# A change to a kernel

A Trainium2 kernel in Tile. Each change is traced through the code before it is run; then its result is given, and at the end why.

## The inputs

From the reference program:

~~~python
D_MODEL = 2048
BATCH = 1
SEQ = 256
DEPTH = 1
MIX_W = D_MODEL
DN_HEADS = 8
DN_HEAD_DIM = MIX_W // (2 * DN_HEADS)
DN_W = DN_HEADS * DN_HEAD_DIM
SB_HEADS = 8
SB_HEAD_DIM = MIX_W // (2 * SB_HEADS)
SB_W = SB_HEADS * SB_HEAD_DIM
CONV_K = 4
DN_CHUNK = 64
SB_BLOCK = 128
D_FF = ((8 * D_MODEL // 3 + 255) // 256) * 256
PLE_DIM = 256
RMS_EPS = 1e-6
L2_EPS = 1e-6
IN_SIZES = (DN_W, DN_W, DN_W, DN_W, DN_HEADS, DN_HEADS, SB_W, SB_W, SB_W)
IN_COLS = sum(IN_SIZES)
IN_SPLITS = tuple(int(s) for s in np.cumsum(IN_SIZES)[:-1])
kernel_name = "hybrid_deltanet_stickbreaking_macaron_block"
_drawn_inputs = setup_inputs
def setup_inputs(seed: int = 0) -> dict:
    key = jax.random.key(seed)
    ks = jax.random.split(key, 24)
    f32 = jnp.float32
    nrm = lambda k, shape, fan_in: jax.random.normal(k, shape, f32) * (fan_in ** -0.5)
    gain = lambda k, shape: 1.0 + 0.02 * jax.random.normal(k, shape, f32)
    dt = jnp.exp(jax.random.uniform(ks[20], (DEPTH, DN_HEADS), f32, np.log(1e-3), np.log(1e-1)))
    return {
        "x": jax.random.normal(ks[0], (BATCH, SEQ, D_MODEL), f32),
        "p": jax.random.normal(ks[1], (DEPTH, BATCH, SEQ, PLE_DIM), f32),
        "ffn1_norm": gain(ks[2], (DEPTH, D_MODEL)),
        "ffn1_w_gu": nrm(ks[3], (DEPTH, D_MODEL, 2 * D_FF), D_MODEL),
        "ffn1_w_down": nrm(ks[4], (DEPTH, D_FF, D_MODEL), D_FF),
        "mix_norm": gain(ks[5], (DEPTH, D_MODEL)),
        "w_in": nrm(ks[6], (DEPTH, D_MODEL, IN_COLS), D_MODEL),
        "dn_conv": nrm(ks[7], (DEPTH, CONV_K, 3 * DN_W), CONV_K),
        "dn_a_log": jnp.log(jax.random.uniform(ks[8], (DEPTH, DN_HEADS), f32, 1.0, 16.0)),
        "dn_dt_bias": dt + jnp.log(-jnp.expm1(-dt)),
        "dn_out_norm": gain(ks[9], (DEPTH, DN_HEAD_DIM)),
        "w_out": nrm(ks[10], (DEPTH, MIX_W, D_MODEL), MIX_W),
        "ffn2_norm": gain(ks[11], (DEPTH, D_MODEL)),
        "ffn2_w_gu": nrm(ks[12], (DEPTH, D_MODEL, 2 * D_FF), D_MODEL),
        "ffn2_w_down": nrm(ks[13], (DEPTH, D_FF, D_MODEL), D_FF),
        "ple_norm": gain(ks[14], (DEPTH, D_MODEL)),
        "ple_w_gate": nrm(ks[15], (DEPTH, D_MODEL, D_MODEL), D_MODEL),
        "ple_w_proj": nrm(ks[16], (DEPTH, PLE_DIM, D_MODEL), PLE_DIM),
        "final_norm": gain(ks[17], (D_MODEL,)),
    }
def setup_inputs(seed=0):
    import zlib
    import numpy as np
    out = dict(_drawn_inputs(seed))
    spreads = {}
    factors = {'ffn1_norm': 6.215,
     'mix_norm': 3.966,
     'dn_out_norm': 22.244,
     'ffn2_norm': 22.129,
     'ple_norm': 200.0,
     'final_norm': 22.538,
     'ple_w_gate': 30.872,
     'p': 8.0,
     'ple_w_proj': 8.0}
    for name, (base, spread) in spreads.items():
        noise = np.random.default_rng([zlib.crc32(name.encode()), seed]).standard_normal(out[name].shape)
        drawn = base * np.exp(spread * noise) if base else spread * noise
        out[name] = __import__('jax').numpy.asarray(drawn.astype(out[name].dtype))
    for name, factor in factors.items():
        out[name] = (out[name] * factor).astype(out[name].dtype)
    return out
~~~

## The kernel

This version passes the check below. Parts that the changes do not touch are left out, as marked.

~~~python
from contextlib import ExitStack
import numpy as np
import concourse.bass as bass
import concourse.tile as tile
from concourse import mybir
from concourse._compat import with_exitstack
from concourse.masks import make_identity
F32 = mybir.dt.float32
F32R = mybir.dt.float32r
AF = mybir.ActivationFunctionType
ALU = mybir.AluOpType
AX = mybir.AxisListType
P = 128
T = 256
D = 2048
DFF = 5632
NB = 512
KD = D // P
KF = DFF // P
H = 8
LEAD = 2
PARTS = ((0, 3), (3, 7), (7, 11))
NS = 4
NS_DOWN = tuple(3 if i1 - i0 == 4 else 2 for i0, i1 in PARTS)
W_IN_ORDER = (2, 0, 4, 3, 1, 5, 8, 10, 12, 9, 11, 13, 6, 7)
NS_BEHIND = 2
PLAIN = {"1": 2, "2": 1}
EPS = 1e-6
QSCALE = P ** -0.5
@with_exitstack
def block_kernel(ctx, tc, a, out):
    nc = tc.nc
    PSUM = bass.MemoryType.PSUM
    cp = ctx.enter_context(tc.tile_pool(name="cp", bufs=1))
    wp = ctx.enter_context(tc.tile_pool(name="wp", bufs=1))
    act = ctx.enter_context(tc.tile_pool(name="act", bufs=1))
    sm = ctx.enter_context(tc.tile_pool(name="sm", bufs=1))
    ps = ctx.enter_context(tc.tile_pool(name="ps", bufs=1, space=PSUM))
    def mm_ps(name):
        return ps.tile([P, NB], F32, tag="mm", name=name, bufs=4)
    def mx_ps(name):
        return ps.tile([P, NB], F32, tag="mx", name=name, bufs=4)
    lanes = Lanes(4)
    dr = ctx.enter_context(tc.tile_pool(name="dr", bufs=1, space=bass.MemoryType.DRAM))
    def weight_pair(src, pool=wp, bufs=3, parts=1):
        raw = wp.tile([P, 2, NB], F32, tag="raw", name="raw", bufs=4)
        hi = pool.tile([P, 2, NB], F32R, tag="whi", name="whi", bufs=bufs)
        lo = pool.tile([P, 2, NB], F32R, tag="wlo", name="wlo", bufs=bufs)
        for i in range(parts):
            j = slice(2 * i // parts, 2 * (i + 1) // parts)
            nc.sync.dma_start(out=raw[:, j, :], in_=src[:, j, :])
        for i in range(parts):
            j = slice(2 * i // parts, 2 * (i + 1) // parts)
            nc.scalar.copy(hi[:, j, :], raw[:, j, :])
            nc.vector.tensor_tensor(out=lo[:, j, :], in0=raw[:, j, :], in1=hi[:, j, :], op=ALU.subtract)
        return hi, lo
    order, split, done = [], [], [0, 0]
    def next_weights():
        ahead = max(1, min(LEAD, done[1] // 2))
        while done[0] < len(order):
            kind, src = order[done[0]]
            if kind != "load" and sum(k == kind for k, _ in split) > (ahead if kind == "pair" else 1):
                break
            done[0] += 1
            if kind == "load":
                src()
            elif kind == "sum":
                split.append((kind, next(src.sums)))
            else:
                split.append((kind, weight_pair(src, parts=2 if not done[1] and not split else 1)))
        done[1] += 1
        return split.pop(0)[1]
    def accumulate(outs, xs, nk):
        for g in range(nk // 2):
            whi, wlo = next_weights()
            for j in range(2):
                k = 2 * g + j
                xh, xl = xs(k)
                for t in range(2):
# ... lines 80 to 83 left out
                    nc.tensor.matmul(outs[t], xl[:, c], whi[:, j, :], start=False, stop=sp)
            lanes.step()
    def products(ps_t, t, xs, ws, n):
        for g, (whi, wlo) in enumerate(ws):
            for j in range(2):
                k = 2 * g + j
                xh, xl = xs(k)
                c = slice(t * P, (t + 1) * P)
                nc.tensor.matmul(ps_t, xh[:, c], whi[:, j, n], start=k == 0, stop=False)
                nc.tensor.matmul(ps_t, xh[:, c], wlo[:, j, n], start=False, stop=False)
                nc.tensor.matmul(ps_t, xl[:, c], whi[:, j, n], start=False, stop=k == 2 * len(ws) - 1)
    zero = act.tile([P, NB], F32, tag="junk", name="zero", bufs=1)
# ... lines 96 to 99 left out
    fill = sm.tile([P, 64], F32, tag="fill", name="fill")
    nc.gpsimd.memset(fill, 0.0)
    gains = cp.tile([P, 4, KD], F32, tag="gains", name="gains")
    nc.scalar.dma_start(out=gains, in_=a["gains"])
    h = act.tile([P, 2, D], F32, tag="h", name="h")
    ident = cp.tile([P, P], F32, tag="ident", name="ident")
    make_identity(nc, ident)
    mhalf = cp.tile([P, 2 * H], F32, tag="mhalf", name="mhalf")
    nc.vector.memset(mhalf, -0.5)
    warm = cp.tile([P, 16], F32, tag="warm", name="warm")
    nc.scalar.copy(warm, mhalf)
    def new_nT():
        hi = [act.tile([P, 4, T], F32R, tag="nTh", name="nTh", bufs=4) for _ in range(4)]
        lo = [act.tile([P, 4, T], F32R, tag="nTl", name="nTl", bufs=4) for _ in range(4)]
        return hi, lo
    def picker(hi, lo):
        return lambda k: (hi[k // 4][:, k % 4, :], lo[k // 4][:, k % 4, :])
    def split_scaled(hi, lo, src, gain):
        nc.scalar.activation(hi, src, AF.Copy, scale=gain)
        nc.vector.scalar_tensor_tensor(out=lo, in0=src, scalar=gain, in1=hi.bitcast(F32),
                                       op0=ALU.mult, op1=ALU.subtract)
    def transposed(src, dst=None):
        scr = dr.tile([P, 2, 4, P], F32, tag="scr", name="scr", bufs=2)
        tmp = [act.tile([P, 4, P], F32, tag="nat", name="tb", bufs=4) for _ in range(2)]
# ... lines 124 to 130 left out
        if dst is None:
            dst = [act.tile([P, 4, P], F32, tag="nat", name="tT", bufs=4) for _ in range(2)]
# ... lines 133 to 142 left out
    def norm_block_behind(nT, which, j, tmp):
        hi, lo = nT
        yield
        tT = tmp()
        yield from transposed(lambda t: h[:, t, block(j)], tT)
        for kk in range(4):
            split_scaled(*(n[j][:, kk, :].rearrange("p (t q y) -> p (t q) y", t=2, q=4) for n in (hi, lo)),
                         tT[:, :, :, 32 * kk:32 * kk + 32].rearrange("p t q y -> p (t q) y"),
                         gains[:, which, 4 * j + kk:4 * j + kk + 1])
            if kk == 1:
                yield
    def norm_block(nT, which, j, tmp, new=mx_ps):
        if j < 3:
            lanes.add(0, norm_block_behind(nT, which, j, tmp))
            return
        hi, lo = nT
        for kk in range(2):
            tr = new("tr_n")
# ... lines 161 to 165 left out
            for q in range(2):
                k = 4 * j + 2 * kk + q
                split_scaled(hi[j][:, 2 * kk + q, :], lo[j][:, 2 * kk + q, :],
                             tr[:, q * T:(q + 1) * T], gains[:, which, k:k + 1])
    def sumsq(stat, t, c, col):
        n = c.stop - c.start
        junk = act.tile([P, NB], F32, tag="junk", name="junk", bufs=1)
        nc.scalar.activation(junk[:, 0:n], h[:, t, c], AF.Square, accum_out=stat[:, t, col:col + 1])
    def block(j):
        return slice(j * NB, (j + 1) * NB)
    def new_stat():
        st = sm.tile([P, 2, 5], F32, tag="stat", name="stat", bufs=2)
        nc.vector.memset(st, 0.0)
        return st
    def rstd(stat, t=None):
        st, n = (stat, 2) if t is None else (stat[:, t:t + 1, :], 1)
        r = sm.tile([P, n], F32, tag="rstd", name="rstd", bufs=2)
        nc.vector.tensor_reduce(out=r, in_=st, axis=AX.X, op=ALU.add)
        nc.vector.tensor_scalar(out=r, in0=r, scalar1=1.0 / D, scalar2=EPS, op0=ALU.mult, op1=ALU.add)
        r2 = sm.tile([P, n], F32, tag="rstd2", name="rstd2", bufs=2)
        nc.gpsimd.tensor_tensor(out=r2, in0=r, in1=mhalf[:, 0:n], op=ALU.pow)
        return r2
    current, sides = [None], {}
    class Group:
        def __init__(self, kind, part, src, quarters, ns, bank, nb=0):
            self.kind, self.part, self.src, self.ns, self.nb, self.bank = kind, part, src, ns, nb, bank
            self.quarters, self.raw, self.first = quarters, {}, False
            self.last = part == len(PARTS) - 1
            self.banks = self.follower = None
            self.plain = [(b, g) for b in range(2) for g in range(ns, len(src[0]))]
            if kind == "dn" and nb == 0:
                self.plain.sort(key=lambda x: x[1] >= len(src[0]) - 2)
            elif kind == "behind":
                self.plain.sort(key=lambda x: x[1] // 2)
            self.sums = self.all_sums()
        def new_banks(self):
            new = mx_ps if self.bank else mm_ps
            self.banks = [new(x) for x in (("d0", "d1") * 2 if self.kind == "dn" else ("g0", "g1", "u0", "u1"))]
        def load(self, j, b):
            self.raw[j, b] = raw = current[0].tile([P, NS, NB], F32, tag=self.home[j, b], name="R")[:, 0:self.ns]
            self.queue.dma_start(out=raw, in_=self.quarters[b][j])
        def loads(self, last=None):
            free = [last.home[q] for q in ((0, 1), (1, 0), (1, 1), (0, 0))] if last else ["R0", "R1", "R2", "R3"]
            self.queue = nc.gpsimd if last else nc.sync
            use = (0, 0), (0, 1), (1, 1), (1, 0)
            self.home = dict(zip(use, free))
            return [("load", lambda q=q: self.load(*q)) for q in use]
        def all_sums(self):
            fp = current[0]
            def halved(j, b):
                w = self.raw[j, b]
                hi = fp.tile([P, NS, NB], F32R, tag="shi", name="shi", bufs=2)[:, 0:self.ns]
                lo = fp.tile([P, NS, NB], F32R, tag="slo", name="slo", bufs=2)[:, 0:self.ns]
                keep(nc.scalar.copy(hi, w))
                nc.vector.tensor_tensor(out=lo, in0=w, in1=hi, op=ALU.subtract)
                return hi, lo
            def keep(ins):
                return tc.keep_in_program_order(ins) if self.first == "2" else ins
            def add(x, y):
                keep(nc.vector.tensor_tensor(out=self.raw[x], in0=self.raw[x], in1=self.raw[y], op=ALU.add))
            def add_loaded(x, y):
                if self.first:
                    return add(x, y)
                nc.gpsimd.dma_start(out=self.raw[x], in_=self.quarters[y[1]][y[0]], accum_op=ALU.add)
            for i, q in enumerate(((0, 0), (0, 0), (0, 0), (0, 1), (1, 0), (1, 1), (0, 0))):
                ws = halved(*q)
                if i == 0:
                    add((0, 0), (0, 1))
                    add_loaded((0, 1), (1, 1))
                elif i == 1:
                    add((0, 0), (1, 1))
                elif i == 2:
                    add_loaded((0, 0), (1, 0))
                yield ws
        def product(self, i):
            if i == 0:
                self.new_banks()
            c11, c21, c12, c22 = self.banks
            out = (c21, c12, c21, c21, c11, c12, c21)[i]
            whi, wlo = next_weights()
            if i == 0 and self.first == "2":
                for x in (c11, c22):
                    nc.tensor.matmul(x, sides[self.kind](0, 0)[0], whi[:, 0, :], start=True, stop=True,
                                     skip_group_check=True)
            for g in range(self.ns):
                xh, xl = sides[self.kind](i, g)
                st, sp = i < 2 and g == 0, i < 4 and g == self.ns - 1
                nc.tensor.matmul(out, xh, whi[:, g, :], start=st, stop=False, skip_group_check=True)
                nc.tensor.matmul(out, xh, wlo[:, g, :], start=False, stop=False, skip_group_check=True)
                nc.tensor.matmul(out, xl, whi[:, g, :], start=False, stop=sp, skip_group_check=True)
            if i < 2:
                nc.scalar.copy((c11, c22)[i], out)
            elif i < 4:
                part = act.tile([P, NB], F32, tag="nat", name="part", bufs=4)
                nc.scalar.copy(part, c21)
                x = (c12, c22)[i - 2]
                nc.vector.tensor_tensor(out=x, in0=x, in1=part, op=ALU.subtract)
    def plan(n):
        def sources(name, blk):
            q, pairs = a[name + "q"][blk], a[name][blk]
            return [q[:, :, g, :].rearrange("j p n -> p j n") for g in range(q.shape[2])] + \
                [pairs[g] for g in range(pairs.shape[0])], q
        groups = []
        for p, (i0, i1) in enumerate(PARTS):
            for i in range(i0, i1):
                plain = PLAIN[n]
                if i < plain:
                    src = [([a[f"w_gu{n}0"][2 * i + b][g] for g in range(KD // 2)], None) for b in range(2)]
                else:
                    src = [sources("w_gu" + n, 2 * (i - plain) + b) for b in range(2)]
                groups.append(Group("gu", p, [x[0] for x in src], [x[1] for x in src], NS if i >= plain else 0,
                                    len(groups) % 2))
            for nb in (0, 2):
                src = [sources(f"w_down{n}{p}", nb + b) for b in range(2)]
                groups.append(Group("dn", p, [x[0] for x in src], [x[1] for x in src], NS_DOWN[p], len(groups) % 2, nb))
        if n == "2":
            src = [sources("w_behind", b) for b in range(2)]
            groups.append(Group("behind", len(PARTS), [x[0] for x in src], [x[1] for x in src], NS_BEHIND,
                                len(groups) % 2))
        if n == "1":
            groups[0].plain.sort(key=lambda x: x[1])
        made, carried = [], []
        for i, group in enumerate(groups):
            group.follower = follower = groups[i + 1] if i + 1 < len(groups) else None
            after = groups[i + 2] if i + 2 < len(groups) else None
            n_plain = len(group.plain)
            at, loads, carried = [], {0: carried}, []
            if follower is not None and follower.ns:
                first = 8 if not group.ns else 4 if follower.kind == "behind" else \
                    1 if group.kind == follower.kind else 2
                at = [min(first + j, n_plain - 1) for j in range(7)]
                if not group.ns:
                    follower.first = n
                    loads.setdefault(max(at[0] - 5, 0), []).extend(follower.loads())
                if after is not None and after.ns:
                    *three, last = after.loads(follower)
                    for x, one in zip((4, 5, 6), three):
                        loads.setdefault(at[x], []).append(one)
                    carried = [last]
            todo = []
            for j, (b, g) in enumerate(group.plain):
                todo.append(("plain", (b, g)))
                order.append(("pair", group.src[b][g]))
                if group.kind == "behind" and g == KD // 2 - 1:
                    order.append(("pair", a["w_pp"][b]))
                for x in range(7):
                    if at and at[x] == j:
                        todo.append(("seventh", x))
                        order.append(("sum", follower))
                order.extend(loads.get(j, []))
            made.append((group, todo))
        return made
    ffn_plan = {"1": plan("1")}
    order += [("pair", a["w_in"][blk][g]) for blk in W_IN_ORDER for g in range(KD // 2)]
    order += [("pair", a["w_out"][nb][g]) for nb in range(4) for g in range(KD // 2)]
    ffn_plan["2"] = plan("2")
    order += [("pair", a["w_pg"][2][g]) for g in range(KD // 2)] + [("pair", a["w_pp"][2])]
    order.append(("pair", a["w_pp"][3]))
    def halves(kind, his, los, ns, wait=0):
        for _ in range(wait):
            yield
        fp = current[0]
        sh = fp.tile([P, NS, 2, 2, P], F32R, tag="Sh", name="Sh")
        sl = fp.tile([P, NS, 2, 2, P], F32R, tag="Sl", name="Sl")
        def side(i, g):
            if i in (0, 4, 6):
                k, t = 2 * (g % 2) + (i > 0), i // 6
                c = slice(t * P, (t + 1) * P)
                return his[g // 2][:, k, c], los[g // 2][:, k, c]
            j, t = {1: (1, 1), 2: (0, 0), 3: (0, 1), 5: (1, 0)}[i]
            return sh[:, g, j, t, :], sl[:, g, j, t, :]
        sides[kind] = side
        for g0 in range(0, ns, 2):
            n = min(2, ns - g0)
            hi, lo = his[g0 // 2], los[g0 // 2]
            keep = lambda ins: ins
            if g0 and n == 1:
                keep = tc.keep_in_program_order
                yield
            if n == 2:
                x = fp.tile([P, 2 * NB], F32, tag="sil", name="S")
            else:
                x = act.tile([P, NB], F32, tag="nat", name="S", bufs=4)
            keep(nc.vector.tensor_tensor(out=x, in0=hi[:, 0:2 * n].bitcast(F32).rearrange("p k x -> p (k x)"),
                                         in1=lo[:, 0:2 * n].bitcast(F32).rearrange("p k x -> p (k x)"), op=ALU.add))
            xv = x.rearrange("p (g j t y) -> p g j t y", g=n, j=2, t=2)
            a11, a12, a21, a22 = (xv[:, :, j, t, :] for t in range(2) for j in range(2))
            for o, y, z, op in ((a22, a21, a22, ALU.subtract), (a21, a11, a21, ALU.subtract),
                                (a11, a22, a11, ALU.subtract), (a12, a11, a12, ALU.add)):
                nc.vector.tensor_tensor(out=o, in0=y, in1=z, op=op)
            sx = [y[:, g0:g0 + n].rearrange("p g j t y -> p (g j t y)") for y in (sh, sl)]
            nc.scalar.copy(sx[0], x)
            nc.vector.tensor_tensor(out=sx[1], in0=x, in1=sx[0], op=ALU.subtract)
            yield
    def ffn(n, nT, r, scale, next_norm, stat):
        xs = picker(*nT)
        late = callable(r)
        with tc.tile_pool(name="ffn", bufs=1) as fp:
            hTh, hTl = [], []
            def down_input(u, sil, th, tl, last):
                queue, keep = (nc.sync, lambda x: x) if last else (nc.scalar, tc.keep_in_program_order)
                for t in range(2):
                    nc.vector.scalar_tensor_tensor(out=sil[:, t, :], in0=u[t], scalar=r[:, t:t + 1], in1=sil[:, t, :],
                                                   op0=ALU.mult, op1=ALU.mult)
                yield
                tb = fp.tile([P, 4, 2, P], F32, tag="tT", name="tb")
                for t in range(2):
                    nc.vector.transpose(tb[:, :, t].rearrange("p c (j x) -> p c j x", j=4),
                                        sil[:, t, :].rearrange("p (j c x) -> p c j x", j=4, c=4))
                if not last:
                    yield
                scr = dr.tile([P, 4, 2, P], F32, tag="scr2", name="scr2", bufs=2)
                for q in range(4):
                    keep(queue.dma_start(out=scr[:, q].rearrange("(c x) t i -> x c (t i)", c=4),
                                         in_=tb[32 * q:32 * q + 32].rearrange("x c t i -> x c (t i)")))
                for _ in range(2 if last else 4):
                    yield
                tT = fp.tile([P, 4, 2, P], F32, tag="tT", name="tT")
                keep(nc.sync.dma_start(out=tT, in_=scr))
                for _ in range(last or 6):
                    yield
                for t in range(2):
                    hi, lo = (x[:, :, t * P:(t + 1) * P].rearrange("p j (q y) -> p q j y", q=4) for x in (th, tl))
                    tv = tT[:, :, t].rearrange("p q (j y) -> p q j y", j=4)
                    keep(nc.scalar.copy(hi, tv))
                    keep(nc.vector.tensor_tensor(out=lo, in0=tv, in1=hi, op=ALU.subtract))
            def gated(g):
                sil = fp.tile([P, 2, NB], F32, tag="sil", name="sil")
                for t in range(2):
                    nc.scalar.activation(sil[:, t, :], g[t], AF.Silu, scale=r[:, t:t + 1])
                return sil
            nxt = None
            current[0] = fp
            lanes.add(1, halves("gu", *nT, NS, 6 if late else 0))
            for group, todo in ffn_plan[n]:
                if group.kind == "behind":
                    break
                dn = group.kind == "dn"
                i0 = PARTS[group.part][0]
                if dn and group.nb and not group.last:
                    lanes.add(1, halves("gu", *nT, NS))
                elif dn and group.nb and group.follower:
                    lanes.add(1, halves("behind", *nxt, NS_BEHIND, 4))
                elif not dn and group.follower.kind == "dn":
                    lanes.add(1, halves("dn", hTh[i0:], hTl[i0:], NS_DOWN[group.part]))
                if dn and group.last and nxt is None:
                    nxt = new_nT()
                if group.banks is None:
                    group.new_banks()
                for kind, one in todo:
                    if kind == "seventh":
                        group.follower.product(one)
                        continue
                    b, g = one
                    whi, wlo = next_weights()
                    for j in range(2):
                        k = 2 * g + j
                        xh, xl = picker(hTh, hTl)(2 * PARTS[group.part][0] * 2 + k) if dn else xs(k)
                        st, sp = not group.ns and k == 0, k == 2 * len(group.src[b]) - 1
                        for t in range(2):
                            c = slice(t * P, (t + 1) * P)
                            out = group.banks[2 * b + t]
                            nc.tensor.matmul(out, xh[:, c], whi[:, j, :], start=st, stop=False, skip_group_check=True)
                            nc.tensor.matmul(out, xh[:, c], wlo[:, j, :], start=False, stop=False, skip_group_check=True)
                            nc.tensor.matmul(out, xl[:, c], whi[:, j, :], start=False, stop=sp, skip_group_check=True)
                    lanes.step()
                    if g < len(group.src[b]) - 1:
                        continue
                    outs = group.banks[2 * b:2 * b + 2]
                    if dn:
                        nb = group.nb + b
                        for t in range(2):
                            hb = h[:, t, block(nb)]
                            nc.vector.scalar_tensor_tensor(out=hb, in0=outs[t], scalar=scale, in1=hb,
                                                           op0=ALU.mult, op1=ALU.add)
                            if group.last:
                                sumsq(stat, t, block(nb), nb)
                        if group.last:
                            norm_block(nxt, next_norm, nb, lambda: fp.tile([P, 2, 4, P], F32, tag="tT", name="tT"),
                                       mm_ps if group.follower or n == "2" else mx_ps)
                            lanes.advance(0)
                    elif b == 0:
                        if not late:
                            sil = gated(outs)
                    else:
                        if late:
                            r = r()
                            sil = gated(group.banks[0:2])
                            late = False
                        th = fp.tile([P, 4, T], F32R, tag="hTh", name="hTh", bufs=max(i1 - i0 for i0, i1 in PARTS))
                        tl = fp.tile([P, 4, T], F32R, tag="hTl", name="hTl", bufs=max(i1 - i0 for i0, i1 in PARTS))
                        hTh.append(th)
                        hTl.append(tl)
                        i0, i1 = PARTS[group.part]
                        last = (3 if i1 - i0 == 4 else 2) if len(hTh) == i1 else 0
                        gen = down_input(outs, sil, th, tl, last)
                        next(gen)
                        lanes.finish(0)
                        lanes.add(0, gen)
                        if last:
                            lanes.advance(0)
        return nxt
    nT = new_nT()
    def load_x(k0):
        xp = act.tile([P, 2, T], F32, tag="nat", name="xT", bufs=4)
        if k0 == 0:
            nc.sync.dma_start(out=xp[:, 0, :], in_=a["xT"][:, 0, :])
            nc.scalar.dma_start(out=xp[:, 1, :], in_=a["xT"][:, 1, :])
        else:
            nc.sync.dma_start(out=xp, in_=a["xT"][:, k0:k0 + 2, :])
        for k in (k0, k0 + 1):
            split_scaled(nT[0][k // 4][:, k % 4, :], nT[1][k // 4][:, k % 4, :], xp[:, k - k0, :],
                         gains[:, 0, k:k + 1])
    stat = new_stat()
# ... lines 480 to 494 left out
    load_x(0)
    lanes.add(0, first_loads())
    def r1():
        lanes.drain()
        return r_first[0]
    stat2 = new_stat()
    nT = ffn("1", nT, r1, 0.5, 1, stat2)
    stat = stat2
    r = rstd(stat)
    stat = new_stat()
    nT = mixer(tc, nc, a, act, mm_ps, mx_ps, accumulate, picker, new_nT, norm_block, sumsq, block, lanes, transposed,
               nT, r, h, stat, ident, mhalf)
    r = rstd(stat)
    stat = new_stat()
    nT = ffn("2", nT, r, 0.5, 3, stat)
    r = rstd(stat)
    with tc.tile_pool(name="fin", bufs=1) as fp:
        fg = fp.tile([P, D], F32, tag="fg", name="fg")
        nc.scalar.dma_start(out=fg, in_=a["final_norm"].broadcast_to([P, D]))
        ph = fp.tile([P, 2, T], F32R, tag="ph", name="ph")
        pl = fp.tile([P, 2, T], F32R, tag="pl", name="pl")
        def split_p():
            pT = act.tile([P, 2, T], F32, tag="nat", name="pT", bufs=4)
            nc.sync.dma_start(out=pT, in_=a["pT"])
            for _ in range(3):
                yield
            nc.scalar.copy(ph, pT)
            nc.vector.tensor_tensor(out=pl, in0=pT, in1=ph, op=ALU.subtract)
        lanes.add(2, split_p())
        stat = new_stat()
        hf = fp.tile([P, 2, D], F32, tag="hf", name="hf")
        xs = picker(*nT)
        def gated(e, gt, c, t, col):
            n = c.stop - c.start
            s = act.tile([P, NB], F32, tag="nat", name="sg", bufs=4)[:, 0:n]
            nc.scalar.activation(s, gt, AF.Sigmoid, scale=r[:, t:t + 1])
            nc.vector.tensor_tensor(out=s, in0=e, in1=s, op=ALU.mult)
            nc.vector.tensor_tensor(out=h[:, t, c], in0=h[:, t, c], in1=s, op=ALU.add)
            sumsq(stat, t, c, col)
            nc.vector.tensor_tensor(out=hf[:, t, c], in0=h[:, t, c], in1=fg[:, c], op=ALU.mult)
        def embed(new):
            e = [new("e") for _ in range(2)]
            accumulate(e, lambda k: (ph[:, k, :], pl[:, k, :]), 2)
            return e
        group, todo = ffn_plan["2"][-1]
        for _, (nb, g) in todo:
            whi, wlo = next_weights()
            for j in range(2):
                k = 2 * g + j
                xh, xl = xs(k)
                for t in range(2):
                    c = slice(t * P, (t + 1) * P)
                    gt, sp = group.banks[2 * nb + t], k == KD - 1
                    nc.tensor.matmul(gt, xh[:, c], whi[:, j, :], start=False, stop=False, skip_group_check=True)
                    nc.tensor.matmul(gt, xh[:, c], wlo[:, j, :], start=False, stop=False, skip_group_check=True)
                    nc.tensor.matmul(gt, xl[:, c], whi[:, j, :], start=False, stop=sp, skip_group_check=True)
            lanes.step()
            if g == KD // 2 - 1:
                e = embed(mm_ps)
                for t in range(2):
                    gated(e[t], group.banks[2 * nb + t], block(nb), t, nb)
        gt = [mm_ps("gt") for _ in range(2)]
        accumulate(gt, xs, KD)
        e = embed(mx_ps)
        for t in range(2):
            gated(e[t], gt[t], block(2), t, 2)
        e = embed(mx_ps)
        ws = [weight_pair(a["w_pg"][3][g], fp, KD // 2) for g in range(KD // 2)]
        for t in range(2):
            n = NB >> t
            for i in range(NB // n):
                gt = mm_ps("gt")[:, 0:n]
                products(gt, t, xs, ws, slice(i * n, (i + 1) * n))
                gated(e[t][:, i * n:(i + 1) * n], gt, slice(3 * NB + i * n, 3 * NB + (i + 1) * n), t, 3 + i)
            rt = rstd(stat, t)
            for j in range(4):
                c = slice(j * NB, (j + 1) * NB)
                if j == 0:
                    nc.scalar.activation(hf[:, t, c], hf[:, t, c], AF.Copy, scale=rt)
                else:
                    nc.vector.tensor_scalar(out=hf[:, t, c], in0=hf[:, t, c], scalar1=rt, scalar2=None, op0=ALU.mult)
                queue = nc.sync if j % 2 else nc.scalar
                queue.dma_start(out=out[t * P:(t + 1) * P, c], in_=hf[:, t, c])
class Lanes:
    def __init__(self, n):
        self.q = [[] for _ in range(n)]
    def add(self, lane, gen):
        self.q[lane].append(gen)
    def advance(self, lane):
        if self.q[lane]:
            try:
                next(self.q[lane][0])
            except StopIteration:
                self.q[lane].pop(0)
    def step(self):
        for lane in range(len(self.q)):
            self.advance(lane)
    def finish(self, lane):
        while self.q[lane]:
            self.advance(lane)
    def drain(self):
        while any(self.q):
            self.step()
def mixer(tc, nc, a, act, mm_ps, mx_ps, accumulate, picker, new_nT, norm_block, sumsq, block, lanes, transposed,
          nT, r, h, stat, ident, mhalf):
    xs = picker(*nT)
    C64 = P // 2
    CONV, CHAIN, STICK, SYSTEM = 0, 1, 2, 3
    blocks = list(W_IN_ORDER)
    with tc.tile_pool(name="mix", bufs=1) as mp, \
            tc.tile_pool(name="dram", bufs=1, space=bass.MemoryType.DRAM) as dp:
        one = mp.tile([P, 1], F32, tag="one", name="one")
        nc.gpsimd.memset(one, 1.0)
        tri = mp.tile([P, P], F32, tag="tri", name="tri")
        nc.gpsimd.memset(tri, 1.0)
        nc.gpsimd.affine_select(out=tri, in_=tri, pattern=[[1, P]], compare_op=ALU.is_ge, fill=0.0,
                                base=0, channel_multiplier=-1)
        nc.gpsimd.memset(tri[0:C64, C64:P], 0.0)
        conv = mp.tile([P, 3 * H, 4], F32, tag="conv", name="conv")
        nc.scalar.dma_start(out=conv, in_=a["conv"])
        onorm = mp.tile([P, P], F32, tag="onorm", name="onorm")
        nc.scalar.dma_start(out=onorm, in_=a["dn_out_norm"].broadcast_to([P, P]))
        alog = mp.tile([P, H], F32, tag="alog", name="alog")
        nc.scalar.dma_start(out=alog, in_=a["a_log"].broadcast_to([P, H]))
        dtb = mp.tile([P, H], F32, tag="dtb", name="dtb")
        nc.scalar.dma_start(out=dtb, in_=a["dt_bias"].broadcast_to([P, H]))
        Z = mp.tile([P, H, P], F32, tag="Z", name="Z")
        nc.gpsimd.memset(Z, 0.0)
        X = mp.tile([P, H, C64], F32, tag="X", name="X")
        nc.gpsimd.memset(X, 0.0)
        def natural(blk):
            assert blk == blocks.pop(0)
            o = [mm_ps("pj") for _ in range(2)]
            accumulate(o, xs, KD)
            return o
        def to_sbuf(o, dst=None):
            res = []
            for t in range(2):
                s = dst[t] if dst else act.tile([P, NB], F32, tag="nat", name="nat", bufs=4)
                nc.scalar.activation(s, o[t], AF.Copy, scale=r[:, t:t + 1])
                res.append(s)
            return res
        def transpose_pair(nat, pr):
            tr = mx_ps("tr_p")
            for q in range(2):
                for t in range(2):
                    nc.tensor.transpose(tr[:, q * T + t * P:q * T + (t + 1) * P],
                                        nat[t][:, (2 * pr + q) * P:(2 * pr + q + 1) * P], ident)
            return tr
        def transpose4(name, src):
            tr = mx_ps(name)
            for c in range(4):
                nc.tensor.transpose(tr[:, c * P:(c + 1) * P], src(c), ident)
            return tr
        def bc(x):
            return x.rearrange("p (c o) -> p c o", o=1).broadcast_to([P, 4, P])
        def v3(x):
            return x.rearrange("p (c e) -> p c e", c=4)
        def s2(name):
            return mp.tile([P, NB], F32, tag="s2", name=name, bufs=4)
        def w4(name, dt=F32):
            return mp.tile([P, 4 * T], dt, tag="w4", name=name, bufs=6)
        def small(name):
            return mp.tile([P, 2, H], F32, tag=name, name=name)
        xa, beta, nbeta, g, tmp = small("xa"), small("beta"), small("nbeta"), small("g"), small("tmp")
        sB, eG, eT = small("sB"), small("eG"), small("eT")
        cs = mp.tile([P, 3, 2, H], F32, tag="cs", name="cs")
        gc, g1, g2 = cs[:, 0], cs[:, 1], cs[:, 2]
        decayed = []
        def decay_and_beta():
            wab = mp.tile([P, KD, 16], F32, tag="sol", name="wabr")
# ... lines 666 to 668 left out
            wpads = [mp.tile([P, 4, P], F32R, tag="s2", name="wpad", bufs=4) for _ in range(2)]
# ... lines 670 to 692 left out
            ab = mp.tile([P, 2, 16], F32, tag="ab", name="ab")
# ... lines 694 to 703 left out
            ea = mp.tile([P, H], F32, tag="ea", name="ea")
# ... lines 705 to 714 left out
            nc.tensor.matmul(cs_ps[:, 0:16], tri, gflat, start=True, stop=True)
            nc.tensor.matmul(cs_ps[:, 16:32], one[0:C64].broadcast_to([C64, P]), gflat[0:C64], start=True, stop=True)
            cs2_ps = mx_ps("cs2")
            nc.tensor.matmul(cs2_ps[:, 0:16], one[C64:P].broadcast_to([C64, P]), gflat[C64:P], start=True, stop=True)
            csf = cs.rearrange("p c t h -> p (c t h)")
            nc.vector.tensor_copy(csf[:, 0:32], cs_ps[:, 0:32])
# ... lines 721 to 730 left out
        fill = mp.tile([P, 88], F32, tag="fill", name="fill")
        nc.gpsimd.memset(fill, 0.0)
        knq = [[mp.tile([P, 4, 2, P], F32, tag="kq", name="knq", bufs=4) for _ in range(2)] for _ in range(2)]
        kdec = [mp.tile([P, NB], F32, tag="kd", name="kdec", bufs=2) for _ in range(2)]
        vn_ = [w4("v").rearrange("p (t x) -> p t x", t=2) for _ in range(2)]
        rq = [mp.tile([P, 8], F32, tag="rq", name="rq", bufs=2) for _ in range(2)]
        ready = [0, 0]
        def rnorm(tr, ss, t):
            for c in range(4):
                junk = act.tile([P, NB], F32, tag="junk", name="junk", bufs=1)
                nc.scalar.activation(junk[:, 0:P], tr[:, c * P:(c + 1) * P], AF.Square,
                                     accum_out=ss[:, t * 4 + c:t * 4 + c + 1])
        def inv_sqrt(ss, dst):
            nc.vector.tensor_scalar(out=dst, in0=ss, scalar1=EPS, scalar2=None, op0=ALU.add)
            nc.gpsimd.tensor_tensor(out=dst, in0=dst, in1=mhalf[:, 0:8], op=ALU.pow)
        def conv_silu(nat, part, hg):
            y = mp.tile([P, 4 * T + P], F32, tag="cT", name="cT", bufs=4)[:, 0:4 * T]
# ... lines 748 to 774 left out
            else:
                ss = mp.tile([P, 8], F32, tag="ss", name="ss", bufs=2)
# ... lines 777 to 796 left out
        def dn_block(part, hg):
            nat = to_sbuf(natural(2 * part + hg))
            lanes.add(CONV, conv_silu(nat, part, hg))
        o_nat = [mp.tile([P, 2, NB], F32, tag="onat", name="onat", bufs=2) for _ in range(2)]
        systems, solved, chain_done = {}, [False, False], [False, False]
        def system(hg):
            hs = slice(hg * 4, hg * 4 + 4)
            kq = knq[hg]
            while not decayed:
                yield
            dec = w4("dec").rearrange("p (t c i) -> p t c i", t=2, c=4)
# ... lines 808 to 820 left out
            AT = w4("AT").rearrange("p (t c i) -> p t c i", t=2, c=4)
# ... lines 822 to 835 left out
            N = dec.rearrange("p t c i -> p (t c) i")
            sc = dp.tile([H, 4, 32, 32], F32, tag="sc", name="sc", bufs=2)
            for b in range(4):
                nc.sync.dma_start(out=sc[:, b].rearrange("x j i -> j x i"),
                                  in_=N[32 * b:32 * b + 32, :, 32 * b:32 * b + 32])
            while hg and not solved[0]:
                yield
            L = mp.tile([P, 4 * T], F32, tag="lt", name="L")
            nc.sync.dma_start(out=L, in_=sc.rearrange("x b j i -> (x b) (j i)")
                              .rearrange("q (o n) -> q o n", o=1).broadcast_to([32, 4, 1024]))
            sol = mp.tile([P, 8, 32], F32, tag="sol", name="sol")
# ... lines 847 to 850 left out
        def chain(hg):
            hs = slice(hg * 4, hg * 4 + 4)
            kq, v, o = knq[hg], vn_[hg], o_nat[hg]
            while hg not in systems:
                yield
            AT, N, L, sol = systems[hg]
            nc.vector.memset(L[:, 0:1024:33], 1.0)
            Lv = L.rearrange("p (j i) -> p i j", j=32)
            for i in range(1, 32):
                pm = mp.tile([P, 8, 32], F32, tag="pm", name="pm")
# ... lines 861 to 865 left out
            sc2 = dp.tile([H, 4, 32, 32], F32, tag="sc2", name="sc2", bufs=2)
# ... lines 867 to 907 left out
            def each(pst, lhs, rhs):
                for c in range(4):
                    cc = slice(c * P, (c + 1) * P)
                    nc.tensor.matmul(pst[:, cc], lhs(c), rhs[:, cc], start=True, stop=True)
# ... lines 912 to 918 left out
            S = s2("S")
# ... lines 920 to 926 left out
            R = s2("R")
# ... lines 928 to 941 left out
            coef = mp.tile([P, 8], F32, tag="coef", name="coef", bufs=2)
# ... lines 943 to 961 left out
        def sb_transposed(nat, dst, part, hg):
            if part == 0:
                parts = yield from transposed(lambda t: nat[t])
                qv = dst.rearrange("p (c t q y) -> p t q c y", c=4, t=2, q=4)
                for t in range(2):
                    nc.scalar.copy(qv[:, t], parts[t].rearrange("p q (c y) -> p q c y", c=4))
            else:
                yield from transposed(lambda t: nat[t], dst.rearrange("p (t q x) -> p t q x", t=2, q=4))
            sb_ready[hg] += 1
        def sb_block(part, hg):
            full = mp.tile([P, 4 * T], F32, tag="sb", name="sb", bufs=6)
            o = natural(8 + 2 * part + hg)
            (sq, sk, sv)[part].append(full)
            if part < 2:
                lanes.add(CONV, sb_transposed(to_sbuf(o), full, part, hg))
            else:
                to_sbuf(o, [full[:, t * NB:(t + 1) * NB] for t in range(2)])
                sb_ready[hg] += 1
        sbT = ([], [])
        def stick_a(hd):
# ... lines 982 to 987 left out
            st = mp.tile([P, 3, P + T], F32, tag="cT", name="st", bufs=4)
# ... lines 989 to 995 left out
            for b, w in ((0, P), (P, T)):
                nc.vector.tensor_tensor_scan(out=pr[:, b:b + w][:, ::-1], data0=om[:, b:b + w][:, ::-1],
                                             data1=one.broadcast_to([P, w]), initial=1.0, op0=ALU.mult, op1=ALU.mult)
            for b, w in ((0, P), (P, T)):
                nc.vector.tensor_tensor(out=sg[:, b:b + w - 1], in0=sg[:, b:b + w - 1],
                                        in1=pr[:, b + 1:b + w], op=ALU.mult)
            return st
        def stick_b(st):
            at = mx_ps("at")
            for b in range(3):
                nc.tensor.transpose(at[:, b * P:(b + 1) * P], st[:, 0, b * P:(b + 1) * P], ident)
            nc.scalar.copy(st[:, 1], at[:, 0:P + T])
        def stick_c(hd, st):
            hg, c = hd // 4, hd % 4
            aT = st[:, 1]
            o = mx_ps("so")
            nc.tensor.matmul(o[:, 0:T], sv[hg][:, c * P:(c + 1) * P], aT[:, 0:T], start=True, stop=False)
            nc.tensor.matmul(o[:, P:T], sv[hg][:, NB + c * P:NB + (c + 1) * P], aT[:, T:T + P], start=False, stop=True)
            hi, lo = sbT[0][hg][:, c, :], sbT[1][hg][:, c, :]
            nc.scalar.copy(hi, o[:, 0:T])
            nc.vector.tensor_tensor(out=lo, in0=o[:, 0:T], in1=hi, op=ALU.subtract)
        def stick():
            while not chain_done[0] or 1 not in systems:
                yield
            for part in range(2):
                sbT[part].append(mp.tile([P, 4, T], F32R, tag="kq", name="sbT", bufs=4))
# ... lines 1022 to 1035 left out
        def gate(y, hg):
            while not chain_done[hg]:
                yield
            for t in range(2):
                nc.vector.tensor_tensor(out=y[t], in0=y[t], in1=o_nat[hg][:, t], op=ALU.mult)
            yT = mp.tile([P, 4 * T + P], F32, tag="cT", name="yT", bufs=4)[:, 0:4 * T] \
                .rearrange("p (t q x) -> p t q x", t=2, q=4)
            yield from transposed(lambda t: y[t], yT)
            if hg == 0:
                th, tl = (mp.tile([P, 4 * T], F32R, tag="sb", name="dnT", bufs=6)
                          .rearrange("p (c x) -> p c x", c=4) for _ in range(2))
            else:
                th, tl = (mp.tile([P, 4, T], F32R, tag="kq", name="dnT", bufs=4) for _ in range(2))
            for t in range(2):
                hi, lo = (x[:, :, t * P:(t + 1) * P].rearrange("p j (q y) -> p q j y", q=4) for x in (th, tl))
                tv = yT[:, t].rearrange("p q (j y) -> p q j y", j=4)
                nc.scalar.copy(hi, tv)
                nc.vector.tensor_tensor(out=lo, in0=tv, in1=hi, op=ALU.subtract)
            dnT[0].append(th)
            dnT[1].append(tl)
        lanes.add(CHAIN, decay_and_beta())
        for hg in range(2):
            for part in (1, 0, 2):
                dn_block(part, hg)
            lanes.add(SYSTEM, system(hg))
            lanes.add(CHAIN, chain(hg))
        lanes.add(STICK, stick())
        for hg in range(2):
            for part in range(3):
                sb_block(part, hg)
        for hg in range(2):
            zp = natural(6 + hg)
            y = [act.tile([P, NB], F32, tag="nat", name="zg", bufs=4) for _ in range(2)]
            for t in range(2):
                nc.scalar.activation(y[t], zp[t], AF.Silu, scale=r[:, t:t + 1])
            lanes.add(CONV, gate(y, hg))
        nxt = new_nT()
        def pick(k):
            oT, hg = ((dnT, 0), (sbT, 0), (sbT, 1), (dnT, 1))[k // 4]
            while len(oT[0]) <= hg or oT is sbT and lanes.q[STICK]:
                lanes.step()
            return oT[0][hg][:, k % 4, :], oT[1][hg][:, k % 4, :]
        for nb in range(4):
# ... lines 1079 to 1084 left out
            norm_block(nxt, 2, nb, lambda: mp.tile([P, 4 * T + P], F32, tag="cT", name="tT", bufs=4)[:, 0:4 * T]
                       .rearrange("p (t q x) -> p t q x", t=2, q=4))
    return nxt
def _blocks(w, cols=NB):
    k, n = w.shape
    return np.ascontiguousarray(w.reshape(k // 256, 2, P, n // cols, cols).transpose(3, 0, 2, 1, 4))
def _parted(m, name, b, ns):
    m[name + "q"] = np.ascontiguousarray(b[:, :ns].transpose(0, 3, 2, 1, 4))
    m[name] = np.ascontiguousarray(b[:, ns:])
def _layout(i):
    f = {k: np.asarray(v) for k, v in i.items()}
# ... lines 1096 to 1101 left out
    for n in "12":
# ... lines 1103 to 1107 left out
        b = _blocks(f[f"ffn{n}_w_down"][0])
        for p, (i0, i1) in enumerate(PARTS):
            _parted(m, f"w_down{n}{p}", b[:, 2 * i0:2 * i1], NS_DOWN[p])
    _parted(m, "w_behind", _blocks(f["ple_w_gate"][0])[0:2], NS_BEHIND)
    w = f["w_in"][0]
# ... lines 1113 to 1126 left out
def kernel(**inputs):
# ... lines 1128 to 1131 left out
    for name, v in _layout(inputs).items():
        arrays[f"in_{name}"] = v
        aps[name] = nc.dram_tensor(f"in_{name}", v.shape, mybir.dt.from_np(v.dtype), kind="ExternalInput").ap()
    out = nc.dram_tensor("out_dram", (T, D), F32, kind="ExternalOutput").ap()
# ... lines 1136 to 1140 left out
~~~

## The check

Each version is built for the chip and then run in the instruction-level simulator with its race detector on. The run must end, and the outputs must be finite and agree with the reference within bounds. A version can fail by a data race, a semaphore race, a deadlock, NaN or inf, wrong values, a read of memory that it has not written, or a refusal by the build. The simulator fills memory that was never written with NaN and refuses most reads of bytes that still belong to an earlier tile. Tile gives a tile its slot at its first write; tiles of one tag take their slots in the order in which the code first writes them, while other ready work may be reordered; a deadlock over slots is found when the kernel is built.

## Change 1, to the kernel above

~~~diff
--- before.py
+++ after.py
@@ -321,7 +321,7 @@
     ffn_plan["2"] = plan("2")
     order += [("pair", a["w_pg"][2][g]) for g in range(KD // 2)] + [("pair", a["w_pp"][2])]
     order.append(("pair", a["w_pp"][3]))
-    def halves(kind, his, los, ns, wait=0):
+    def halves(kind, his, los, ns, wait=0, at_once=2):
         for _ in range(wait):
             yield
         fp = current[0]
@@ -335,19 +335,20 @@
             j, t = {1: (1, 1), 2: (0, 0), 3: (0, 1), 5: (1, 0)}[i]
             return sh[:, g, j, t, :], sl[:, g, j, t, :]
         sides[kind] = side
-        for g0 in range(0, ns, 2):
-            n = min(2, ns - g0)
-            hi, lo = his[g0 // 2], los[g0 // 2]
+        for g0 in range(0, ns, at_once):
+            n = min(at_once, ns - g0)
+            k0 = 2 * (g0 % 2)
+            hi, lo = (x[g0 // 2][:, k0:k0 + 2 * n] for x in (his, los))
             keep = lambda ins: ins
-            if g0 and n == 1:
+            if g0 == 2 and n == 1:
                 keep = tc.keep_in_program_order
                 yield
             if n == 2:
                 x = fp.tile([P, 2 * NB], F32, tag="sil", name="S")
             else:
                 x = act.tile([P, NB], F32, tag="nat", name="S", bufs=4)
-            keep(nc.vector.tensor_tensor(out=x, in0=hi[:, 0:2 * n].bitcast(F32).rearrange("p k x -> p (k x)"),
-                                         in1=lo[:, 0:2 * n].bitcast(F32).rearrange("p k x -> p (k x)"), op=ALU.add))
+            keep(nc.vector.tensor_tensor(out=x, in0=hi.bitcast(F32).rearrange("p k x -> p (k x)"),
+                                         in1=lo.bitcast(F32).rearrange("p k x -> p (k x)"), op=ALU.add))
             xv = x.rearrange("p (g j t y) -> p g j t y", g=n, j=2, t=2)
             a11, a12, a21, a22 = (xv[:, :, j, t, :] for t in range(2) for j in range(2))
             for o, y, z, op in ((a22, a21, a22, ALU.subtract), (a21, a11, a21, ALU.subtract),
@@ -356,7 +357,8 @@
             sx = [y[:, g0:g0 + n].rearrange("p g j t y -> p (g j t y)") for y in (sh, sl)]
             nc.scalar.copy(sx[0], x)
             nc.vector.tensor_tensor(out=sx[1], in0=x, in1=sx[0], op=ALU.subtract)
-            yield
+            if not g0 % 2 + n == 1 or g0 + n == ns:
+                yield
     def ffn(n, nT, r, scale, next_norm, stat):
         xs = picker(*nT)
         late = callable(r)
@@ -406,7 +408,7 @@
                     lanes.add(1, halves("gu", *nT, NS))
                 elif dn and group.nb and group.follower:
                     lanes.add(1, halves("behind", *nxt, NS_BEHIND, 4))
-                elif not dn and group.follower.kind == "dn":
+                elif not dn and group.follower.kind == "dn" and not group.part:
                     lanes.add(1, halves("dn", hTh[i0:], hTl[i0:], NS_DOWN[group.part]))
                 if dn and group.last and nxt is None:
                     nxt = new_nT()
@@ -414,7 +416,11 @@
                     group.new_banks()
                 for kind, one in todo:
                     if kind == "seventh":
-                        group.follower.product(one)
+                        follower = group.follower
+                        follower.product(one)
+                        if group.part and not dn and one == 5 and follower.kind == "gu" and follower.follower.kind == "dn":
+                            p = PARTS[group.part][0]
+                            lanes.add(1, halves("dn", Later(hTh, p), Later(hTl, p), NS_DOWN[group.part], 0, 1))
                         continue
                     b, g = one
                     whi, wlo = next_weights()
@@ -575,6 +581,11 @@
                     nc.vector.tensor_scalar(out=hf[:, t, c], in0=hf[:, t, c], scalar1=rt, scalar2=None, op0=ALU.mult)
                 queue = nc.sync if j % 2 else nc.scalar
                 queue.dma_start(out=out[t * P:(t + 1) * P, c], in_=hf[:, t, c])
+class Later:
+    def __init__(self, blocks, first):
+        self.blocks, self.first = blocks, first
+    def __getitem__(self, i):
+        return self.blocks[self.first + i]
 class Lanes:
     def __init__(self, n):
         self.q = [[] for _ in range(n)]
~~~

### Trace

1. The diff, hunk by hunk.
 - `halves` gains `at_once=2`.
 - Its loop steps by `at_once`. `k0 = 2 * (g0 % 2)` picks the columns of each input block, `keep` starts at `g0 == 2 and n == 1`, and `hi`, `lo` are already sliced. Tags touched: "sil", "nat", "Sh", "Sl".
 - The final `yield` becomes conditional.
 - The early `lanes.add(1, halves("dn", ...))` is limited to part 0.
 - In the "seventh" branch, for later parts, `halves("dn", Later(...), ..., 0, 1)` is added after product 5 of the group before the last "gu" group.
 - `Later` is a lazy view of `hTh`/`hTl`. No PSUM bank or semaphore is named.

2. Do the old callers keep their behaviour? With `at_once=2`, "gu" has ns 4: g0 = 0, 2, n = 2, k0 = 0, slice `[:, 0:4]`, as before. `not g0 % 2 + n == 1` parses as not (2 == 1), so each trip yields. Part 0 "dn" and "behind" have ns 2: one trip, one yield. The same instructions come out for these callers.

3. When does the new call fire? PARTS are 3, 4 and 4 groups, and NS_DOWN is (2, 3, 3). In part 1 the gu groups are 3 to 6. Group 5 has follower 6, whose `follower.kind` is "dn", so the condition holds there only; likewise at group 9 in part 2. The dn groups fail `not dn`, and groups 3, 4, 7 and 8 fail because the follower's follower is "gu". In groups 6 and 10 the follower is "dn", so the test `follower.kind == "gu"` stops a second add. Both parts therefore get exactly one halves("dn").

4. Step numbers. A gu group with ns 4 has 2 × (8 − 4) = 8 plain pairs. For group 5, `first` is 1, so product x falls after plain 1 + x: product 5 after plain 6, product 6 after plain 7. The add comes after plain 6's `lanes.step()`. The first advance is in plain 7 of group 5, the next in plain 0 of group 6.

5. The first advance: g0 = 0 has n = 1, k0 = 0, `hTh[3][:, 0:2]`. Since 0 + 1 == 1 and 1 != 3, it does not yield. Then g0 = 1 has k0 = 2, `hTh[3][:, 2:4]`; 1 + 1 = 2, so it yields. Both trips write `sh[:, 0]` and `sh[:, 1]` from [P, 512] sums, the columns that the n = 2 form covered in one go. In plain 0 of group 6, g0 = 2 reaches the extra `yield`; in plain 1 it computes from `hTh[4][:, 0:2]` and ends the loop, as 2 + 1 == ns.

6. Are `hTh[3]` and `hTh[4]` written first? The `down_input` of group 3 joins lane 0 at the end of group 3. After `next(gen)`, it needs 12 advances: one for the transposes, four to the last of its scratch yields, six for the wait after the load, one to write. Group 4 gives 8, and `lanes.finish(0)` at the end of group 4 runs the rest. So `hTh[3]` is written before group 5. By the same count `hTh[4]` is written by `finish(0)` at the end of group 5, before plain 0 of group 6. The read in plain 7 of group 5 touches only block 3. Had the call used at_once = 2 with no yield between the blocks, block 4 would have been at risk; the `yield` after g0 = 1 closes that.

7. Index range: `Later[0]` is `hTh[3]` when five entries (0 to 4) exist, and `Later[1]` is `hTh[4]`. `hTh` is only appended to, so later calls of `side` meet the same tiles as the former slice. In part 2 the indices are 7 and 8, by the same reasoning.

8. Is "Sh" still needed by "gu" when "dn" takes its single slot? `side` uses `sh` for i = 1, 2, 3 and 5, while `if i in (0, 4, 6)` returns `his` slices. Product 6 of group 6's weights, issued after the new writes in program order, therefore does not read `sh`. Product 5's matmuls come before the add. The slot's release depends on those matmuls, and Tile makes the first write of the new tile wait for it. The next "gu" halves are added in the nb = 2 dn group, where they were. No cycle: every reader of the old tile stands earlier in the code than the new first write. A trigger at product 4 would have put the new first write before a reader of the old tile here; product 5 is the last reader.

9. Temporaries. "sil" has one slot, and in group 5 the tile from `gated` lives from plain 3 until its transposes at the group's end. An `S` from "sil" in plain 7 would ask for that slot while it is held, with its user earlier in the code than the holder's last read. With `at_once` 1, n is 1 and the branch `x = act.tile([P, NB], F32, tag="nat", ...)` is taken, so "sil" is untouched. "nat" has 4 slots. The other nat tiles in these groups are the `part` tiles of products 2 and 3, whose last read is in the product itself. The two `S` tiles of plain 7 end with their subtraction into `sl`. At most a few are live in code order.

10. Are the products fed in time? In group 6 `first` is 2, so product 0 follows plain 2 and product 1, the first to read `sh`, follows plain 3. The halves end at plain 1. Product 0 needs `sides["dn"]`, set in plain 7 of group 5; setting it early replaces a part-0 entry whose last product ran in that part's nb = 0 dn group, long before.

11. Does lane 1 hold anything ahead of it? The "gu" halves were added in the preceding nb = 2 dn group, which has 8 or 10 plain steps, against two needed. The lane is empty.

12. Legality and neighbours. The added vector ops have F32 inputs in SBUF on all 128 partitions and shapes [P, 512] or [P, 1, P], the forms used already for n = 1. The `nc.scalar.copy` into `sx[0]` and the subtraction that follows read `x` and `sx[0]`; the Trainium skill's VectorE page says that program order alone does not make a same-engine read-after-write safe, and here Tile tracks these tile accesses and emits the waits. The F32R rounding of `sh` by the copy and the residue in `sl` are elementwise, so the split into two trips changes no value. Sizes are unchanged: no new tag and no larger tile.

13. `all_sums` is partly left out, but the diff does not touch it, and product 6's weights do not depend on `Sh`. `tc.keep_in_program_order` applies to the same single add as before, one step earlier, which keeps its code order valid.

14. Weighing: the riskiest new access is the write of "dn" halves into the single "Sh" slot while product 6 of "gu" is still to come; `if i in (0, 4, 6)` closes it. Next is the read of block 4, closed by `lanes.finish(0)` and the yield after g0 = 1. No fault remains in the printed lines; the forecast is that the version passes.

Verdict before the run: it passes the check (chance of passing: 91 in 100).

### Result

The version passed the check. It also gave the right result on a Trainium2 chip.

## Why change 1 passed

A near version deadlocked:

~~~text
DeadlockException: Deadlock detected!
Tile stat_9615 (needed by I-9616, InstMemset from kernel.py::178) is waiting for a slot of tag 'stat' (without tag= or offset=, a tile's tag is its name) of pool 'sm' (bufs=2); all of that tag's slots are held by stat_116, stat_5416.
Tile S_2679 (needed by I-2680, InstTensorTensor from kernel.py::349) is waiting for a slot of tag 'sil' of pool 'ffn' (bufs=1); all of that tag's slots are held by sil_2526.
Tile R_2949 (needed by I-2950, InstDMACopy from kernel.py::206) is waiting for a slot of tag 'R1' of pool 'ffn' (bufs=1); all of that tag's slots are held by R_2548.
[cut]
~~~

From that version to this one:

~~~diff
--- before.py
+++ after.py
@@ -322,5 +322,5 @@
     order += [("pair", a["w_pg"][2][g]) for g in range(KD // 2)] + [("pair", a["w_pp"][2])]
     order.append(("pair", a["w_pp"][3]))
-    def halves(kind, his, los, ns, wait=0):
+    def halves(kind, his, los, ns, wait=0, at_once=2):
         for _ in range(wait):
             yield
@@ -336,9 +336,10 @@
             return sh[:, g, j, t, :], sl[:, g, j, t, :]
         sides[kind] = side
-        for g0 in range(0, ns, 2):
-            n = min(2, ns - g0)
-            hi, lo = his[g0 // 2], los[g0 // 2]
+        for g0 in range(0, ns, at_once):
+            n = min(at_once, ns - g0)
+            k0 = 2 * (g0 % 2)
+            hi, lo = (x[g0 // 2][:, k0:k0 + 2 * n] for x in (his, los))
             keep = lambda ins: ins
-            if g0 and n == 1:
+            if g0 == 2 and n == 1:
                 keep = tc.keep_in_program_order
                 yield
@@ -347,6 +348,6 @@
             else:
                 x = act.tile([P, NB], F32, tag="nat", name="S", bufs=4)
-            keep(nc.vector.tensor_tensor(out=x, in0=hi[:, 0:2 * n].bitcast(F32).rearrange("p k x -> p (k x)"),
-                                         in1=lo[:, 0:2 * n].bitcast(F32).rearrange("p k x -> p (k x)"), op=ALU.add))
+            keep(nc.vector.tensor_tensor(out=x, in0=hi.bitcast(F32).rearrange("p k x -> p (k x)"),
+                                         in1=lo.bitcast(F32).rearrange("p k x -> p (k x)"), op=ALU.add))
             xv = x.rearrange("p (g j t y) -> p g j t y", g=n, j=2, t=2)
             a11, a12, a21, a22 = (xv[:, :, j, t, :] for t in range(2) for j in range(2))
@@ -357,5 +358,6 @@
             nc.scalar.copy(sx[0], x)
             nc.vector.tensor_tensor(out=sx[1], in0=x, in1=sx[0], op=ALU.subtract)
-            yield
+            if not g0 % 2 + n == 1 or g0 + n == ns:
+                yield
     def ffn(n, nT, r, scale, next_norm, stat):
         xs = picker(*nT)
@@ -419,5 +421,5 @@
                         if group.part and not dn and one == 5 and follower.kind == "gu" and follower.follower.kind == "dn":
                             p = PARTS[group.part][0]
-                            lanes.add(1, halves("dn", Later(hTh, p), Later(hTl, p), NS_DOWN[group.part]))
+                            lanes.add(1, halves("dn", Later(hTh, p), Later(hTl, p), NS_DOWN[group.part], 0, 1))
                         continue
                     b, g = one
~~~

The easiest place to break is the early `halves("dn", ...)`. It first advances in the last plain step of the next-to-last "gu" group of a later part. There the single "sil" slot holds the tile that `gated` made at that group's fourth plain step. Its last reads, the `nc.vector.transpose` calls in `down_input`, are written later in the code, in the next group's first `lanes.step()`.

With `at_once` 1, n is 1 on every trip, so `x = act.tile([P, NB], F32, tag="nat", name="S", bufs=4)` is taken and "sil" is not requested. The conditional `yield` keeps both half-trips of the first input block in one advance.

The near version omitted `0, 1` in the call. Its first trip had n 2 and asked "sil" for `S`. The message names exactly this: `S_2679` waits for tag 'sil' of pool 'ffn' (bufs=1), held by `sil_2526`. The rule, from the message and the check's text, is that a tile needs a slot at its first write, and that a deadlock follows where the holder's last readers cannot be reordered ahead of it; here the code puts them after it, and likely the `keep` calls in `down_input` hold them there. The waits on 'R1' and 'stat' are likely consequences.

In the kernel before the change, "dn" `halves` joined one group later, and lane 0's transposes came before lane 1's `S` in the same `lanes.step()`.

The trace in hindsight. Step 9 decided it: it named the "sil" clash that the near version hit and the "nat" branch that avoids it. One phrase there is false: the `gated` tile lives "until its transposes at the group's end". Group 5 is not the last of its part, so only `next(gen)` runs at its end, and the transposes come in the first step of group 6. The clash is the same. "At most a few are live" in step 9 was no count of "nat" slots; the pass settles that the build found no deadlock there. The 12 advances, the plain steps of the three trips and the indices of `Later` recount correctly. The trigger at product 4 in step 8 was not run. Step 13 is wrong that `all_sums` is partly left out: it is printed in full, and the conclusion drawn there stands. Step 12 is loose in giving all the added vector ops F32 inputs: the subtraction into `sl` reads the F32R `sx[0]`, as it did before the change.

To carry over. When generator work is moved earlier in the code, check for each single-slot tag it first writes whether the current holder's last read still stands later in the code, including reads deferred into another lane's next step.
